# A change to a kernel

A Trainium2 kernel in Tile for eight cores. Each change is traced through the code before it is run; then its result is given, and at the end why.

## The inputs

From the reference program:

~~~python
D_MODEL = 1024
BATCH = 1
SEQ = 256
DEPTH = 2
GRID_W = 64
CTX_LEN = 256
HEAD_DIM = 64
HA = 4
DA = HEAD_DIM
HB = 8
KVB = 2
GB = HB // KVB
DH = HEAD_DIM
WINDOW = 128
BLOCK = 128
ROPE_BASE = 10000.0
N_EXPERTS = 16
N_GROUPS = 4
EXPERTS_PER_GROUP = N_EXPERTS // N_GROUPS
TOP_K = 2
D_EXPERT = 512
MOE_CHUNK = 128
EPS = 1e-6
NEG = -1e30
D_QA = HA * 2 * DA
D_VA = HA * 2 * DA
D_QB = HB * DH
D_KB = KVB * DH
D_IN = 2 * D_QA + D_VA + D_QB + 2 * D_KB
D_MIX_OUT = HA * 2 * DA + HB * DH
SPLITS = (D_QA, 2 * D_QA, 2 * D_QA + D_VA, 2 * D_QA + D_VA + D_QB, 2 * D_QA + D_VA + D_QB + D_KB)
kernel_name = "hybrid_diffattn_swa_moe_dit_block"
_drawn_inputs = setup_float32
def setup_float32(seed: int = 0) -> dict:
    key = jax.random.key(0)
    ks = jax.random.split(key, 20)
    def nrm(k, shape, s):
        return jax.random.normal(k, shape, jnp.float32) * s
    return {
        "x": nrm(ks[0], (BATCH, SEQ, D_MODEL), 1.0),
        "c": nrm(ks[1], (BATCH, D_MODEL), 1.0),
        "ctx": nrm(ks[2], (BATCH, CTX_LEN, D_MODEL), 1.0),
        "c_ctx": nrm(ks[3], (D_MODEL,), 1.0),
        "w_ada": nrm(ks[4], (DEPTH, D_MODEL, 6 * D_MODEL), 0.5 * D_MODEL ** -0.5),
        "b_ada": nrm(ks[5], (DEPTH, 6 * D_MODEL), 0.02),
        "norm_attn": 1.0 + nrm(ks[6], (DEPTH, D_MODEL), 0.05),
        "norm_ffn": 1.0 + nrm(ks[7], (DEPTH, D_MODEL), 0.05),
        "w_in": nrm(ks[8], (DEPTH, D_MODEL, D_IN), D_MODEL ** -0.5),
        "w_out": nrm(ks[9], (DEPTH, D_MIX_OUT, D_MODEL), D_MIX_OUT ** -0.5),
        "lambda_qk": nrm(ks[10], (DEPTH, 4, DA), 0.1),
        "subln": 1.0 + nrm(ks[11], (DEPTH, 2 * DA), 0.05),
        "sink": nrm(ks[12], (DEPTH, HB), 0.5),
        "w_router": nrm(ks[13], (D_MODEL, N_EXPERTS), D_MODEL ** -0.5),
        "b_router": nrm(ks[14], (N_EXPERTS,), 0.01),
        "w1": nrm(ks[15], (DEPTH, N_EXPERTS, D_MODEL, D_EXPERT), D_MODEL ** -0.5),
        "w3": nrm(ks[16], (DEPTH, N_EXPERTS, D_MODEL, D_EXPERT), D_MODEL ** -0.5),
        "w2": nrm(ks[17], (DEPTH, N_EXPERTS, D_EXPERT, D_MODEL), D_EXPERT ** -0.5),
        "norm_final": 1.0 + nrm(ks[18], (D_MODEL,), 0.05),
    }
def setup_float32(seed=0):
    import zlib
    import numpy as np
    out = dict(_drawn_inputs(seed))
    spreads = {}
    factors = {'lambda_qk': 3.661, 'sink': 24.006, 'subln': 2.9}
    for name, (base, spread) in spreads.items():
        noise = np.random.default_rng([zlib.crc32(name.encode()), seed]).standard_normal(out[name].shape)
        drawn = base * np.exp(spread * noise) if base else spread * noise
        out[name] = __import__('jax').numpy.asarray(drawn.astype(out[name].dtype))
    for name, factor in factors.items():
        out[name] = (out[name] * factor).astype(out[name].dtype)
    return out
def setup_inputs():
    return {k: jnp.asarray(v).astype(jnp.bfloat16) for k, v in setup_float32(0).items()}
~~~

## The kernel

This version passes the check below. Parts that the changes do not touch are left out, as marked.

~~~python
import math
import ml_dtypes
import numpy as np
import concourse.bass as bass
from concourse import mybir
ACT = mybir.ActivationFunctionType
ALU = mybir.AluOpType
AX = mybir.AxisListType
F32 = mybir.dt.float32
BF = mybir.dt.bfloat16
I32 = mybir.dt.int32
U32 = mybir.dt.uint32
GROUPS = [list(range(8))]
AXES = ("core_a", "core_b", "hbm")
EPS = 1e-6
NEG = -1e30
CAP = 128
# ... lines 18 to 28 left out
def _consts():
    p = np.arange(128)
    ident = np.eye(128, dtype=np.float32)
# ... lines 32 to 38 left out
    ones = np.ones((128, 128), np.float32)
    tau = np.arange(256)
    tok = 32 * ((tau % 128) // 16) + 16 * (tau // 128) + tau % 16
    mask = np.zeros((128, 2, 256), np.float32)
# ... lines 43 to 46 left out
    pos = np.where(((d % 64) // 32 == 0)[:, None], (tok // 64)[None, :], (tok % 64)[None, :]).astype(np.float32)
    ang = pos * inv[d % 16][:, None]
    cos, sin = np.cos(ang), np.sin(ang)
    sel = (p[:, None] % 16 == np.arange(16)[None, :]).astype(np.float32)
    iota = np.broadcast_to(np.arange(1, 129, dtype=np.float32), (128, 128))
    parts = dict(ident=ident, rot=rot, utri=utri, ones=ones, mask=mask.reshape(128, 512), cos=cos, sin=sin, sel=sel, iota=iota)
    off, cols = {}, 0
# ... lines 54 to 57 left out
def kernel(tc, ins, outs):
# ... lines 59 to 69 left out
    with es:
        cp = es.enter_context(tc.sbuf_pool(name="const", bufs=1))
        wp = es.enter_context(tc.sbuf_pool(name="weights", bufs=1))
        sb = es.enter_context(tc.sbuf_pool(name="work", bufs=1))
        wk = es.enter_context(tc.sbuf_pool(name="work2", bufs=2))
        ps = es.enter_context(tc.psum_pool(name="psum", bufs=1))
        def mm_ps(name):
            return ps.tile([128, 512], F32, tag="mm", bufs=5, name=name)
        def tr_ps(name):
            return ps.tile([128, 1024], BF, tag="tr", bufs=2, name=name)
        def sm_ps(name):
            return ps.tile([128, 128], F32, tag="sm", bufs=1, name=name)
        def gather(dst, dst_ap, src_ap, pattern, rearrange=False, **sizes):
            with tc.collective(replica_groups=GROUPS, shared_outs=[dst[:]], sems=1) as cc:
                (recv,) = cc.sems
                kw = dict(rearrange=pattern) if rearrange else dict(repeat=pattern)
                inc = cc.remote_dma_broadcast_einops(dst_ap, src_ap, remote_sem=recv, sizes=sizes or None, **kw)
                cc.wait_inc(recv, inc, acquire=[dst[:]])
        cTr = cp.tile([128, 2, 8], BF, name="cTr")
        sp.dma_start(out=cTr[:, 0, :], in_=ins["c"][0].rearrange("(p k) -> p k", p=128))
# ... lines 90 to 97 stand in the diff
                    ld.ins, after.ins.name, mybir.DependencyInfo(mybir.DependencyClass.Sync, mybir.DependencyReason.DATA),
                    reason="bulk load paced behind exchanges",
                )
        pieces = []
        def pump(n, after=None):
            for _ in range(min(n, len(pieces))):
                gated(pieces.pop(0)(), after)
        def load_ada(l):
            w = ins["w_ada"][l].rearrange("(p k) c -> p k c", k=8)
            def one(h):
                if l == 1 and h == 0:
                    wada.append(wp.tile([128, 8, 768], BF, tag="wada", bufs=1, name="wada1"))
                return sp.dma_start(out=wada[l][:, 2 * h:2 * h + 2, :], in_=w[:, 2 * h:2 * h + 2, :])
            for h in range(4):
                pieces.append(lambda h=h: one(h))
        load_ada(0)
        pump(4)
        xrow = sb.tile([64, 1024], BF, name="xrow")
        sp.dma_start(out=xrow[0:32, :], in_=ins["x"][0])
        sp.dma_start(out=xrow[32:64, :], in_=ins["ctx"][0])
        vrow = cp.tile([56, 128], BF, name="vrow")
# ... lines 119 to 133 left out
        brt = cp.tile([64, 16], BF, name="brt")
        pool.dma_start(out=brt[:], in_=ins["b_router"].partition_broadcast(64))
        rct = cp.tile([128, 32], F32, name="rct")
# ... lines 137 to 139 left out
        def cs(k):
            a, b = coff[k]
            return cst[:, a:b]
        ident, rot, utri, ones = cs("ident"), cs("rot"), cs("utri"), cs("ones")
        mask = cs("mask").rearrange("p (i k) -> p i k", i=2)
        pid = sp.partition_id()
        win, wout, wexp = [], [], []
        for l in range(2):
            win.append(wp.tile([128, 8, 448], BF, name=f"win{l}"))
# ... lines 149 to 159 left out
        def load_wout(l):
            w = ins["w_out"][l].rearrange("(k p) c -> p k c", p=128)
            wout.append(None)
            def one(h):
                if h == 0:
                    wout[l] = wp.tile([128, 8, 1024], BF, tag="wout", bufs=1, name=f"wout{l}")
                return sp.dma_start(out=wout[l][:, 2 * h:2 * h + 2, :], in_=w[:, 2 * h:2 * h + 2, :])
            for h in range(4):
                pieces.append(lambda h=h: one(h))
        def load_exp(l):
            d = {}
            wexp.append(d)
            def one(k, e, h):
                n = 4 if k == "w2" else 8
                if h == 0:
                    d[k, e] = wp.tile([128, n, 4096 // n], BF, tag="wexp", bufs=8, name=f"{k}_{l}_{e}")
                s = slice(h * n // 2, (h + 1) * n // 2)
                return sp.dma_start(out=d[k, e][:, s, :], in_=ins[k][l, e].rearrange("(k p) f -> p k f", p=128)[:, s, :])
            for k, e in (("w1", 0), ("w3", 0), ("w1", 1), ("w3", 1), ("w2", 0), ("w2", 1)):
                for h in range(2):
                    pieces.append(lambda k=k, e=e, h=h: one(k, e, h))
        load_win(0)
        pump(6)
        load_wout(0)
        load_exp(0)
        load_ada(1)
        load_win(1)
        load_wout(1)
        load_exp(1)
        t_ = tr_ps("vT_ps")
        pe.transpose(t_[:, 0:56], vrow[:], ident[0:56, 0:56])
# ... lines 191 to 201 stand in the diff
            pe.transpose(t_[:, k * 64:(k + 1) * 64], xrow[:, k * 128:(k + 1) * 128], ident[0:64, 0:64])
        dve.tensor_copy(xT[:].rearrange("p k r -> p (k r)"), t_[:, 0:512])
        wr = cp.tile([128, 8, 16], F32, name="wr")
# ... lines 205 to 210 stand in the diff
        dve.tensor_reduce(ls[:], lp[:].rearrange("p l j d -> p (l j) d"), AX.X, ALU.add)
        le = cp.tile([64, 4], F32, name="le")
        act.activation(le[:], ls[:], ACT.Exp)
        neglam, sublnT = [], []
        for l in range(2):
            lam_init = 0.8 - 0.6 * math.exp(-0.3 * l)
            t = cp.tile([64, 1], F32, name=f"neglam{l}")
            dve.scalar_tensor_tensor(out=t[:], in0=le[:, 2 * l + 1:2 * l + 2], scalar=-lam_init, in1=le[:, 2 * l:2 * l + 1], op0=ALU.add, op1=ALU.subtract)
            neglam.append(t)
            t = cp.tile([128, 1], F32, name=f"sublnT{l}")
# ... lines 221 to 227 stand in the diff
                    pe.matmul(p_[:, 2 * i:2 * i + 2], lhsT=wada[l][:, k, i * 128:(i + 1) * 128], rhs=cS[:, k, :], start=k == 0, stop=k == 7)
            own = sb.tile([128, 6, 2], F32, name=f"mod_own{l}")
            dve.tensor_tensor(
# ... lines 231 to 236 stand in the diff
            modv.append(v)
            for lst, c6, base in ((Aa, 1, 0), (Af, 4, 16)):
                t = sb.tile([128, 8, 2], F32, name=f"A{c6}_{l}")
# ... lines 240 to 298 stand in the diff
            t1 = wk.tile([128, 2, 256], F32, tag="f1", name="rope1")
            t2 = wk.tile([128, 2, 256], F32, tag="f2", name="rope2")
# ... lines 301 to 486 stand in the diff
            Sw = wk.tile([128, 4, 2, CAP], BF, tag="Sw", bufs=1, name="Sw")
            for t in range(ntl):
                for e in range(2):
                    j = 2 * t + e
# ... lines 491 to 533 stand in the diff
                        pe.matmul(p_[:], lhsT=u[:, f, :], rhs=W["w2", e][:, f, 512 * n:512 * n + 512], start=f == 0, stop=f == 3)
                    if n:
# ... lines 536 to 541 stand in the diff
                    for e in range(2):
                        pe.matmul(p_[:], lhsT=SwT[:, e, t, :], rhs=ysel[:, e, 512 * n:512 * n + 512], start=e == 0, stop=e == 1)
                    o = ysend[:, t, 512 * n:512 * n + 512]
                    if n:
# ... lines 546 to 569 stand in the diff
        for t in range(2):
            (sp if t else act).dma_start(out=ov[:, t], in_=fall[:, t, :])
~~~

## The check

Each version is built for the chip and then run in the instruction-level simulator with its race detector on. The run must end, and the outputs must be finite and agree with the reference within bounds. A version can fail by a data race, a semaphore race, a deadlock, NaN or inf, wrong values, a read of memory that it has not written, or a refusal by the build. The simulator fills memory that was never written with NaN and refuses most reads of bytes that still belong to an earlier tile. Tile gives a tile its slot at its first write; tiles of one tag take their slots in the order in which the code first writes them, while other ready work may be reordered; a deadlock over slots is found when the kernel is built. The race detector takes semaphore waits and drains, with what follows from them, as order. Queue order serves between TensorE's matmuls and transposes, except in the row-tile case below; on another engine it does not order a compute instruction's write after an earlier compute instruction's read, whatever the distance. It also counts as data races, when nothing orders them, two engines on one PSUM bank and 32-partition quadrant, reads included; two matmuls from different row tiles of one tiling mode into one bank and quadrant; and two Pool instructions in which different Q7 cores both read or both write the same 16 partitions, the cores being counted from each operand's start partition. A wait on an engine's compute instruction covers its earlier compute instructions. Most reads of SBUF or PSUM bytes last written under another tensor's name are refused, padding included.

## Change 1, to the kernel above

~~~diff
--- before.py
+++ after.py
@@ -90,8 +90,11 @@
         sp.dma_start(out=cTr[:, 1, :], in_=ins["c_ctx"].rearrange("(p k) -> p k", p=128))
         wada = []
         wada.append(wp.tile([128, 8, 768], BF, tag="wada", bufs=1, name="wada0"))
+        def actset(i):
+            act.add_instruction(mybir.InstLoadActFuncSet(act_func_set_id=i, name=nc.get_next_instruction_name(), engine=act.engine))
+        actset(6)
         epsb = cp.tile([128, 1], F32, name="epsb")
-        pool.memset(epsb[:], EPS)
+        dve.memset(epsb[:], EPS)
         def gated(ld, after):
             if after is not None:
                 tc.add_manual_dep(
@@ -191,11 +194,11 @@
         vT = cp.tile([128, 56], F32, name="vT")
         dve.tensor_copy(vT[:], t_[:, 0:56])
         cth = cp.tile([128, 2, 8], F32, name="cth")
-        act.activation(cth[:], cTr[:], ACT.Tanh, scale=0.5)
-        c1 = cp.tile([128, 2, 8], F32, name="c1")
-        dve.scalar_tensor_tensor(out=c1[:], in0=cth[:], scalar=1.0, in1=cTr[:], op0=ALU.add, op1=ALU.mult)
+        act.activation(cth[:], cTr[:], ACT.Exp, scale=-1.0)
+        dve.tensor_scalar(cth[:], cth[:], 1.0, None, ALU.add)
+        dve.reciprocal(cth[:], cth[:])
         cS = cp.tile([128, 8, 2], BF, name="cS")
-        dve.tensor_scalar(cS[:].rearrange("p k g -> p g k"), c1[:], 0.5, None, ALU.mult)
+        dve.tensor_tensor(cS[:].rearrange("p k g -> p g k"), cth[:], cTr[:], ALU.mult)
         xT = sb.tile([128, 8, 64], F32, name="xT")
         t_ = tr_ps("xT_ps")
         for k in range(8):
@@ -205,6 +208,8 @@
         pool.tensor_copy(wr[:], wrb[:])
         snf = cp.tile([128, 2], F32, name="snf")
         pool.tensor_copy(snf[:], snk[:])
+        brf = cp.tile([64, 16], F32, name="brf")
+        dve.scalar_tensor_tensor(out=brf[:], in0=rct[0:64, 0:16], scalar=-(2.0 ** -22), in1=brt[:], op0=ALU.mult, op1=ALU.add)
         lp = cp.tile([64, 2, 2, 64], F32, name="lp")
         dve.tensor_tensor(lp[:], lamr[:, :, 0::2, :], lamr[:, :, 1::2, :], ALU.mult)
         ls = cp.tile([64, 4], F32, name="ls")
@@ -221,7 +226,7 @@
             dve.tensor_scalar(t[:], vT[:, 52 + l:53 + l], 1.0 - lam_init, None, ALU.mult)
             sublnT.append(t)
         modv, Aa, Af = [], [], []
-        def ada(l):
+        def ada_mm(l):
             p_ = sm_ps(f"ada_ps{l}")
             for i in range(6):
                 for k in range(8):
@@ -231,6 +236,8 @@
                 own[:], p_[:, 0:12].rearrange("p (i g) -> p i g", g=2),
                 vT[:, 40 + 6 * l:46 + 6 * l].unsqueeze(2).to_broadcast([128, 6, 2]), ALU.add,
             )
+            return own
+        def ada_gather(l, own):
             full = sb.tile([128, 96], F32, name=f"mod{l}")
             gather(full, full[:].rearrange("p (r f) -> p r f", r=8), own[:].rearrange("p i g -> p (i g)"), "R p f -> S p R f")
             v = full[:].rearrange("p (c k g) -> p c k g", c=6, k=8)
@@ -240,59 +247,88 @@
                 g = vT[:, base + 8 * l:base + 8 * l + 8].unsqueeze(2).to_broadcast([128, 8, 2])
                 dve.scalar_tensor_tensor(out=t[:], in0=v[:, c6], scalar=1.0, in1=g, op0=ALU.add, op1=ALU.mult)
                 lst.append(t)
-        def rsqrt(dst, src_ps, n, scale, tagp):
-            n_ = src_ps.shape[0]
-            act.activation(dst, src_ps, ACT.Ln, scale=scale, bias=epsb[0:n_])
+        def rsqrt(dst, src_ps, scale):
+            act.activation(dst, src_ps, ACT.Ln, scale=scale, bias=epsb[0:src_ps.shape[0]])
             act.activation(dst, dst, ACT.Exp, scale=-0.5)
-        def xhat(nt):
-            xs = xT[:, :, 0:nt]
+        def ga(ap):
+            return ap.rearrange("p k (g a) -> p k g a", a=32)
+        def gb(v, ks, gs):
+            n, g = ks.stop - ks.start, gs.stop - gs.start
+            return v[:, ks, gs].unsqueeze(3).to_broadcast([128, n, g, 32])
+        def regions(nt, by_k):
+            if by_k or nt == 32:
+                return [(slice(4 * i, 4 * i + 4), slice(0, nt // 32)) for i in range(2)]
+            return [(slice(0, 8), slice(g, g + 1)) for g in range(2)]
+        def residual(parts, ys, gate, A, norm_ps, rows_ps=None):
+            tmp = wk.tile([128, 8, 64], F32, tag="tmp", bufs=1, name="tmp")
+            xA = wk.tile([128, 8, 64], F32, tag="xA", bufs=1, name="xA")
             sq = wk.tile([128, 8, 64], BF, tag="sq", name="sq")
-            act.activation(sq[:, :, 0:nt], xs, ACT.Square)
-            p_ = sm_ps("ss_ps")
+            for (ks, gs), y in zip(parts, ys):
+                s = slice(32 * gs.start, 32 * gs.stop)
+                if y is not None:
+                    dve.tensor_tensor(ga(tmp[:, ks, s]), ga(y), gb(gate, ks, gs), ALU.mult)
+                    dve.tensor_tensor(xT[:, ks, s], xT[:, ks, s], tmp[:, ks, s], ALU.add)
+                act.activation(sq[:, ks, s], xT[:, ks, s], ACT.Square)
+            for (ks, gs) in parts:
+                s = slice(32 * gs.start, 32 * gs.stop)
+                for k in range(ks.start, ks.stop):
+                    pe.matmul(norm_ps[:, s], lhsT=ones, rhs=sq[:, k, s], start=k == 0, stop=k == 7)
+            if rows_ps is not None:
+                n = 32 * parts[-1][1].stop
+                for k in range(8):
+                    pe.matmul(rows_ps[0:n], lhsT=sq[:, k, 0:n], rhs=ones[:, 0:1], start=k == 0, stop=k == 7)
+            for (ks, gs) in parts:
+                s = slice(32 * gs.start, 32 * gs.stop)
+                dve.tensor_tensor(ga(xA[:, ks, s]), ga(xT[:, ks, s]), gb(A, ks, gs), ALU.mult)
+            return xA
+        def warm(lhsT, n):
+            w_ps = mm_ps("warm_ps")
+            for _ in range(n):
+                pe.matmul(w_ps[0:lhsT.shape[-1], :], lhsT=lhsT, rhs=cs("mask"), start=True, stop=True)
+        def shift_rows(l, nt):
+            B = modv[l][:, 3]
+            bx = wk.tile([128, 8, 64], F32, tag="xA", bufs=1, name="bx")
+            pool.tensor_copy(ga(bx[:, :, 0:nt]), gb(B, slice(0, 8), slice(0, nt // 32)))
+            p_ = sm_ps("bw_ps")
             for k in range(8):
-                pe.matmul(p_[:, 0:nt], lhsT=ones, rhs=sq[:, k, 0:nt], start=k == 0, stop=k == 7)
-            rs = wk.tile([128, 64], F32, tag="rs", name="rs")
-            rsqrt(rs[:, 0:nt], p_[:, 0:nt], nt, 1.0 / 1024, "nr")
-            xn = wk.tile([128, 8, 64], F32, tag="xn", bufs=1, name="xn")
-            dve.tensor_tensor(xn[:, :, 0:nt], xs, rs[:, 0:nt].unsqueeze(1).to_broadcast([128, 8, nt]), ALU.mult)
-            return xn
-        def modulate(xn, A, B, nt):
-            h = wk.tile([128, 8, 64], BF, tag="h", name="h")
-            for g in range(nt // 32):
-                s = slice(32 * g, 32 * g + 32)
-                a = A[:, :, g].unsqueeze(2).to_broadcast([128, 8, 32])
-                b = B[:, :, g].unsqueeze(2).to_broadcast([128, 8, 32])
-                dve.tensor_tensor(xn[:, :, s], xn[:, :, s], a, ALU.mult)
-                dve.tensor_tensor(h[:, :, s], xn[:, :, s], b, ALU.add)
-            return h
-        def add_gated(y_ps, gate, nt):
-            y = y_ps[:].rearrange("p (k r) -> p k r", k=8)
-            tmp = wk.tile([128, 8, 64], F32, tag="tmp", bufs=1, name="tmp")
-            for g in range(nt // 32):
-                s = slice(32 * g, 32 * g + 32)
-                b = gate[:, :, g].unsqueeze(2).to_broadcast([128, 8, 32])
-                dve.tensor_tensor(tmp[:, :, s], y[:, :, s], b, ALU.mult)
-                dve.tensor_tensor(xT[:, :, s], xT[:, :, s], tmp[:, :, s], ALU.add)
+                pe.matmul(p_[0:nt, 0:16], lhsT=bx[:, k, 0:nt], rhs=wr[:, k, :], start=k == 0, stop=k == 7)
+            bw = sb.tile([64, 16], F32, tag="Lbw", name=f"bw{l}")
+            dve.tensor_copy(bw[0:nt], p_[0:nt, 0:16])
+            bb = wk.tile([128, 8, 64], BF, tag="bb", bufs=1, name="bb")
+            pool.tensor_copy(bb[:, :, 0:nt], bx[:, :, 0:nt])
+            r_ps = tr_ps("br_ps")
+            for k in range(8):
+                pe.transpose(r_ps[0:nt, 128 * k:128 * k + 128], bb[:, k, 0:nt], ident)
+            brow = sb.tile([64, 1024], BF, tag="Lbrow", name=f"brow{l}")
+            act.copy(brow[0:nt, :], r_ps[0:nt, :])
+            return brow, bw
         def attention(l, h):
             nq = 4 if l == 0 else 2
             hT = sb.tile([128, 8, 512], BF, tag="hT", name=f"hT{l}")
             gather(hT, hT[:], h[:].rearrange("p k r -> p (k r)"), "R p f -> S p R f")
+            shifted = shift_rows(l, 16 * nq)
+            warm(h[:, 0, :], 8)
             hv = hT[:].rearrange("p r (k t a) -> p r k t a", k=8, t=4)
             qk = sb.tile([128, 2, 512], BF, tag="Lqk", name=f"qk{l}")
+            def proj(p_, c0, n, nt):
+                for k in range(8):
+                    pe.matmul(
+                        p_[0:n, 0:128 * nt].rearrange("p (t r a) -> p t r a", t=nt, r=8), lhsT=win[l][:, k, c0:c0 + n],
+                        rhs=hv[:, :, k, 0:nt, :].rearrange("p r t a -> p t r a"), start=k == 0, stop=k == 7,
+                    )
             for m in range(2):
                 nt = nq if m == 0 else 4
                 p_ = mm_ps(f"qk_ps{m}")
-                for k in range(8):
-                    pe.matmul(
-                        p_[:, 0:128 * nt].rearrange("p (t r a) -> p t r a", t=nt, r=8), lhsT=win[l][:, k, 128 * m:128 * m + 128],
-                        rhs=hv[:, :, k, 0:nt, :].rearrange("p r t a -> p t r a"), start=k == 0, stop=k == 7,
-                    )
+                proj(p_, 128 * m, 128, nt)
                 if m == 0:
                     ev = act.activation(qk[:, 0, 0:128 * nt], p_[:, 0:128 * nt], ACT.Copy, scale=0.125)
                     pump(2 if l == 0 else 1, ev)
                 else:
                     dve.tensor_copy(qk[:, 1, :], p_[:])
             v = sb.tile([128, 4, 192], BF, tag="Lv", name=f"v{l}")
+            vT_ = sb.tile([128, 2, 512], BF, tag="LvT", name=f"vTt{l}")
+            va_ps = mm_ps("va_ps")
+            proj(va_ps, 256, 128, 4)
             rp = mm_ps("rot_ps")
             for m in range(2):
                 pe.matmul(rp[:, 256 * m:256 * m + 256], lhsT=rot, rhs=qk[:, m, 0:256], start=True, stop=True)
@@ -301,186 +337,222 @@
             cosb = cs("cos").unsqueeze(1).to_broadcast([128, 2, 256])
             sinb = cs("sin").unsqueeze(1).to_broadcast([128, 2, 256])
             pool.tensor_tensor(t1[:], qk[:, :, 0:256], cosb, ALU.mult)
+            act.copy(vT_[:, 0, :], va_ps[:])
+            vb_ps = mm_ps("vb_ps")
+            proj(vb_ps, 384, 64, 4)
             dve.tensor_tensor(t2[:], rp[:].rearrange("p (m c) -> p m c", m=2), sinb, ALU.mult)
             ev = dve.tensor_tensor(qk[:, :, 0:256], t1[:], t2[:], ALU.add)
             pump(2 if l == 0 else 1, ev)
-            vT_ = sb.tile([128, 2, 512], BF, tag="LvT", name=f"vTt{l}")
-            for m, n in ((0, 128), (1, 64)):
-                p_ = mm_ps("v_ps")
-                for k in range(8):
-                    pe.matmul(
-                        p_[0:n].rearrange("p (t r a) -> p t r a", t=4, r=8), lhsT=win[l][:, k, 256 + 128 * m:256 + 128 * m + n],
-                        rhs=hv[:, :, k, :, :].rearrange("p r t a -> p t r a"), start=k == 0, stop=k == 7,
-                    )
-                act.copy(vT_[0:n, m, :], p_[0:n])
+            act.copy(vT_[0:64, 1, :], vb_ps[0:64])
+            snd = sb.tile([128, 4, 128], BF, tag="Lsnd", name=f"snd{l}")
+            snd2 = sb.tile([128, 4, 64], BF, tag="Lsnd2", name=f"snd2{l}")
+            items = [(0, t) for t in range(nq)] + [(1, t) for t in range(nq)]
+            st = {}
+            def scores(i):
+                b, t = items[i]
+                rows = slice(64 * b, 64 * b + 64)
+                k0, nk = (0, 4) if t < 2 else (2, 2)
+                cols = slice(128 * k0, 128 * (k0 + nk))
+                s_ps = mm_ps("s_ps")
+                sv = s_ps[:, 0:128 * nk]
+                masked = b == 1 and t < 2
+                pe.matmul(sv, lhsT=qk[rows, 0, 128 * t:128 * t + 128], rhs=qk[rows, 1, cols], start=True, stop=not masked)
+                if masked:
+                    pe.matmul(s_ps[:, 0:256], lhsT=ident, rhs=mask[:, t, :], start=False, stop=True)
+                negm = wk.tile([128, 1], F32, tag="negm", bufs=4, name="negm")
+                if b == 0:
+                    dve.tensor_reduce(negm[:], sv, AX.X, ALU.max, negate=True)
+                else:
+                    mx = wk.tile([128, 1], F32, tag="mx", bufs=4, name="mx")
+                    dve.tensor_reduce(mx[:], sv, AX.X, ALU.max)
+                    dve.tensor_scalar(negm[:], mx[:], snf[:, l:l + 1], -1.0, ALU.max, ALU.mult)
+                st[i] = dict(b=b, t=t, k0=k0, nk=nk, sv=sv, negm=negm)
+            def expo(i):
+                d = st[i]
+                n = 128 * d["nk"]
+                d["P"] = wk.tile([128, 512], BF, tag="P", bufs=3, name="P")
+                d["sm"] = wk.tile([128, 1], F32, tag="sum", bufs=4, name="sum")
+                ev = act.activation(d["P"][:, 0:n], d["sv"], ACT.Exp, bias=d["negm"][:], accum_out=d["sm"][:])
+                pump(1 if l == 0 else 2, ev)
+                if d["b"] == 1:
+                    d["se"] = wk.tile([128, 1], F32, tag="se", bufs=4, name="se")
+                    act.activation(d["se"][:], snf[:, l:l + 1], ACT.Exp, bias=d["negm"][:])
+            def flip(i):
+                d = st[i]
+                n = 128 * d["nk"]
+                pt_ps = tr_ps("pt_ps")
+                for k in range(d["nk"]):
+                    pe.transpose(pt_ps[:, 128 * k:128 * k + 128], d["P"][:, 128 * k:128 * k + 128], ident)
+                d["PT"] = wk.tile([128, 512], BF, tag="PT", bufs=3, name="PT")
+                if i % 2 == 0:
+                    dve.tensor_copy(d["PT"][:, 0:n], pt_ps[:, 0:n])
+                else:
+                    act.copy(d["PT"][:, 0:n], pt_ps[:, 0:n])
+            def values(i):
+                d = st[i]
+                b, t = d["b"], d["t"]
+                rinv = wk.tile([128, 1], F32, tag="rinv", bufs=4, name="rinv")
+                if b == 1:
+                    dve.tensor_tensor(d["sm"][:], d["sm"][:], d["se"][:], ALU.add)
+                dve.reciprocal(rinv[:], d["sm"][:])
+                o_ps = mm_ps("o_ps")
+                vc = slice(0, 128) if b == 0 else slice(128, 192)
+                for k in range(d["nk"]):
+                    pe.matmul(o_ps[:, vc], lhsT=d["PT"][:, 128 * k:128 * k + 128], rhs=v[:, d["k0"] + k, vc], start=k == 0, stop=k == d["nk"] - 1)
+                dve.tensor_scalar((snd if b == 0 else snd2)[:, t, :], o_ps[:, vc], rinv[:], None, ALU.mult)
+            scores(0)
+            scores(1)
             vt_ps = tr_ps("vt_ps")
             for t in range(4):
                 pe.transpose(vt_ps[:, 192 * t:192 * t + 128], vT_[:, 0, 128 * t:128 * t + 128], ident)
                 pe.transpose(vt_ps[:, 192 * t + 128:192 * t + 192], vT_[0:64, 1, 128 * t:128 * t + 128], ident[0:64, 0:64])
-            dve.tensor_copy(v[:].rearrange("p t c -> p (t c)"), vt_ps[:, 0:768])
-            snd = sb.tile([128, 4, 128], BF, tag="Lasend", name=f"asend{l}")
-            snd2 = sb.tile([128, 4, 64], BF, tag="Lasend2", name=f"asend2{l}")
-            order = (2, 3, 0, 1) if l == 0 else (0, 1)
-            for t in order:
-                k0 = 0 if t < 2 else 2
-                nk = 4 - k0
-                cols = slice(128 * k0, 512)
-                o_ps = mm_ps("o_ps")
-                for b in range(2):
-                    rows = slice(64 * b, 64 * b + 64)
-                    s_ps = mm_ps("s_ps")
-                    sv = s_ps[:, 0:128 * nk]
-                    masked = b == 1 and t < 2
-                    pe.matmul(sv, lhsT=qk[rows, 0, 128 * t:128 * t + 128], rhs=qk[rows, 1, cols], start=True, stop=not masked)
-                    if masked:
-                        pe.matmul(s_ps[:, 0:256], lhsT=ident, rhs=mask[:, t, :], start=False, stop=True)
-                    negm = wk.tile([128, 1], F32, tag="negm", bufs=4, name="negm")
-                    sm = wk.tile([128, 1], F32, tag="sum", bufs=4, name="sum")
-                    P = wk.tile([128, 512], BF, tag="P", bufs=3, name="P")
-                    if b == 0:
-                        dve.tensor_reduce(negm[:], sv, AX.X, ALU.max, negate=True)
-                    else:
-                        mx = wk.tile([128, 1], F32, tag="mx", bufs=4, name="mx")
-                        dve.tensor_reduce(mx[:], sv, AX.X, ALU.max)
-                        dve.tensor_scalar(negm[:], mx[:], snf[:, l:l + 1], -1.0, ALU.max, ALU.mult)
-                    ev = act.activation(P[:, 0:128 * nk], sv, ACT.Exp, bias=negm[:], accum_out=sm[:])
-                    pump(1 if l == 0 else 2, ev)
-                    if b == 1:
-                        se = wk.tile([128, 1], F32, tag="se", bufs=4, name="se")
-                        act.activation(se[:], snf[:, l:l + 1], ACT.Exp, bias=negm[:])
-                        dve.tensor_tensor(sm[:], sm[:], se[:], ALU.add)
-                    rinv = wk.tile([128, 1], F32, tag="rinv", bufs=4, name="rinv")
-                    dve.reciprocal(rinv[:], sm[:])
-                    pt_ps = tr_ps("pt_ps")
-                    for k in range(nk):
-                        pe.transpose(pt_ps[:, 128 * k:128 * k + 128], P[:, 128 * k:128 * k + 128], ident)
-                    PT = wk.tile([128, 512], BF, tag="PT", bufs=3, name="PT")
-                    if b == 0:
-                        dve.tensor_copy(PT[:, 0:128 * nk], pt_ps[:, 0:128 * nk])
-                    else:
-                        act.copy(PT[:, 0:128 * nk], pt_ps[:, 0:128 * nk])
-                    vc = slice(0, 128) if b == 0 else slice(128, 192)
-                    for k in range(nk):
-                        pe.matmul(o_ps[:, vc], lhsT=PT[:, 128 * k:128 * k + 128], rhs=v[:, k0 + k, vc], start=k == 0, stop=k == nk - 1)
-                    dve.tensor_scalar((snd if b == 0 else snd2)[:, t, :], o_ps[:, vc], rinv[:], None, ALU.mult)
+            expo(0)
+            act.copy(v[:].rearrange("p t c -> p (t c)"), vt_ps[:, 0:768])
+            n = len(items)
+            for i in range(n):
+                if i + 2 < n:
+                    scores(i + 2)
+                if i + 1 < n:
+                    expo(i + 1)
+                flip(i)
+                if i >= 1:
+                    values(i - 1)
+            values(n - 1)
             nr = 16 * nq
             rec = sb.tile([64, 8, 128], BF, tag="Larecv", name=f"arecv{l}")
             rec2 = sb.tile([64, 8, 64], BF, tag="Larecv2", name=f"arecv2{l}")
             pat = "R (S a) t c -> S (t a) R c"
             with tc.collective(replica_groups=GROUPS, shared_outs=[rec[:], rec2[:]], sems=2) as cc:
                 i0 = cc.remote_dma_broadcast_einops(rec[0:nr], snd[:, 0:nq, :], remote_sem=cc.sems[0], rearrange=pat, sizes=dict(a=16))
+                cc.wait_inc(cc.sems[0], i0, acquire=[rec[:]])
                 i1 = cc.remote_dma_broadcast_einops(rec2[0:nr], snd2[:, 0:nq, :], remote_sem=cc.sems[1], rearrange=pat, sizes=dict(a=16))
-                cc.wait_inc(cc.sems[0], i0, acquire=[rec[:]])
                 cc.wait_inc(cc.sems[1], i1, acquire=[rec2[:]])
-            d = wk.tile([64, 4, 128], F32, tag="f1", name="dd")
+            d = wk.tile([64, 4, 128], BF, tag="dd", bufs=1, name="dd")
             dve.scalar_tensor_tensor(out=d[0:nr], in0=rec[0:nr, 1::2, :], scalar=neglam[l][0:nr], in1=rec[0:nr, 0::2, :], op0=ALU.mult, op1=ALU.add)
-            dsq = wk.tile([64, 4, 128], F32, tag="f2", name="dsq")
-            act.activation(dsq[0:nr], d[0:nr], ACT.Square)
-            ss = wk.tile([64, 4], F32, tag="dss", name="dss")
-            dve.tensor_reduce(ss[0:nr], dsq[0:nr], AX.X, ALU.add)
-            rs = wk.tile([64, 4], F32, tag="drs", name="drs")
-            rsqrt(rs[0:nr], ss[0:nr], 4, 1.0 / 128, f"dr{l}")
-            dn = wk.tile([64, 4, 128], BF, tag="dn", bufs=1, name="dn")
-            dve.tensor_tensor(dn[0:nr], d[0:nr], rs[0:nr].unsqueeze(2).to_broadcast([nr, 4, 128]), ALU.mult)
             mix_ps = tr_ps("mix_ps")
             mixT = wk.tile([128, 8, 64], BF, tag="mixT", bufs=1, name="mixT")
             mv = mix_ps[:, 0:512].rearrange("p (k r) -> p k r", k=8)
             for j in range(4):
-                pe.transpose(mv[:, 4 + j, 0:nr], rec2[0:nr, 2 * j:2 * j + 2, :].rearrange("p j c -> p (j c)"), ident[0:nr, 0:nr])
+                pe.transpose(mv[:, j, 0:nr], d[0:nr, j, :], ident[0:nr, 0:nr])
+            dsq = wk.tile([128, 4, 64], BF, tag="dsq", bufs=1, name="dsq")
+            act.activation(dsq[:, :, 0:nr], mv[:, 0:4, 0:nr], ACT.Square)
+            ds_ps = mm_ps("ds_ps")
+            dsv = ds_ps[:, 0:256].rearrange("p (j r) -> p j r", j=4)[:, :, 0:nr]
+            pe.matmul(dsv, lhsT=ones, rhs=dsq[:, :, 0:nr], start=True, stop=True)
+            rs = wk.tile([128, 4, 64], F32, tag="drs", bufs=1, name="drs")
+            rsqrt(rs[:, :, 0:nr], dsv, 1.0 / 128)
+            dve.scalar_tensor_tensor(out=mixT[:, 0:4, 0:nr], in0=mv[:, 0:4, 0:nr], scalar=sublnT[l][:], in1=rs[:, :, 0:nr], op0=ALU.mult, op1=ALU.mult)
+            mix2 = tr_ps("mix2")
+            mv2 = mix2[:, 0:256].rearrange("p (k r) -> p k r", k=4)
             for j in range(4):
-                pe.transpose(mv[:, j, 0:nr], dn[0:nr, j, :], ident[0:nr, 0:nr])
-            act.copy(mixT[:, 4:8, 0:nr], mv[:, 4:8, 0:nr])
-            dve.tensor_scalar(mixT[:, 0:4, 0:nr], mv[:, 0:4, 0:nr], sublnT[l][:], None, ALU.mult)
-            y_ps = mm_ps("oy_ps")
-            yv = y_ps[:].rearrange("p (k r) -> p k r", k=8)
-            for c in range(8):
-                for k in range(8):
-                    pe.matmul(yv[:, c, 0:nr], lhsT=wout[l][:, k, 128 * c:128 * c + 128], rhs=mixT[:, k, 0:nr], start=k == 0, stop=k == 7)
-            add_gated(y_ps, modv[l][:, 2], nr)
-        def route(xn, B, nt):
-            hf = wk.tile([128, 8, 64], F32, tag="tmp", bufs=1, name="hf")
-            for g in range(nt // 32):
-                s = slice(32 * g, 32 * g + 32)
-                pool.tensor_tensor(hf[:, :, s], xn[:, :, s], B[:, :, g].unsqueeze(2).to_broadcast([128, 8, 32]), ALU.add)
+                pe.transpose(mv2[:, j, 0:nr], rec2[0:nr, 2 * j:2 * j + 2, :].rearrange("p j c -> p (j c)"), ident[0:nr, 0:nr])
+            act.copy(mixT[:, 4:8, 0:nr], mv2[:, :, 0:nr])
+            ys = []
+            for hh in range(2):
+                y_ps = mm_ps("oy_ps")
+                yv = y_ps[:, 0:256].rearrange("p (k r) -> p k r", k=4)
+                for c in range(4):
+                    for k in (4, 5, 6, 7, 0, 1, 2, 3):
+                        pe.matmul(yv[:, c, 0:nr], lhsT=wout[l][:, k, 512 * hh + 128 * c:512 * hh + 128 * c + 128], rhs=mixT[:, k, 0:nr], start=k == 4, stop=k == 3)
+                ys.append(yv[:, :, 0:nr])
+            return ys, shifted
+        def route(xA, rsr, bw, nt):
             p_ = sm_ps("rt_ps")
             for k in range(8):
-                pe.matmul(p_[0:nt, 0:16], lhsT=hf[:, k, 0:nt], rhs=wr[:, k, :], start=k == 0, stop=k == 7)
+                pe.matmul(p_[0:nt, 0:16], lhsT=xA[:, k, 0:nt], rhs=wr[:, k, :], start=k == 0, stop=k == 7)
             def tl(n, w, dt=F32):
                 return wk.tile([64, w], dt, tag=n, name=n)
             s, sbb = tl("r_s", 16), tl("r_sb", 16)
-            act.activation(s[0:nt], p_[0:nt, 0:16], ACT.Exp, scale=-1.0)
+            dve.scalar_tensor_tensor(out=s[0:nt], in0=p_[0:nt, 0:16], scalar=rsr[0:nt], in1=bw[0:nt], op0=ALU.mult, op1=ALU.add)
+            act.activation(s[0:nt], s[0:nt], ACT.Exp, scale=-1.0)
+            actset(0)
             dve.tensor_scalar(s[0:nt], s[0:nt], 1.0, None, ALU.add)
             dve.reciprocal(s[0:nt], s[0:nt])
-            dve.tensor_tensor(sbb[0:nt], s[0:nt], brt[0:nt], ALU.add)
+            dve.tensor_tensor(sbb[0:nt], s[0:nt], brf[0:nt], ALU.add)
             s4 = sbb[0:nt].rearrange("p (g e) -> p g e", g=4)
             pr = wk.tile([64, 4, 6], F32, tag="r_pr", name="r_pr")
             dve.tensor_tensor(pr[0:nt, :, 0:3], s4[:, :, 0:3], s4[:, :, 1:4], ALU.add)
             dve.tensor_tensor(pr[0:nt, :, 3:5], s4[:, :, 0:2], s4[:, :, 2:4], ALU.add)
             dve.tensor_tensor(pr[0:nt, :, 5:6], s4[:, :, 0:1], s4[:, :, 3:4], ALU.add)
-            gs = tl("r_gs", 8)
-            pool.memset(gs[0:nt, 4:8], NEG)
-            dve.tensor_reduce(gs[0:nt, 0:4], pr[0:nt], AX.X, ALU.max)
-            g8, gi, gf = tl("r_g8", 8), tl("r_gi", 8, U32), tl("r_gf", 1)
-            dve.max(g8[0:nt], gs[0:nt])
-            dve.max_index(gi[0:nt], g8[0:nt], gs[0:nt])
-            dve.tensor_copy(gf[0:nt], gi[0:nt, 0:1])
-            mk = tl("r_mk", 16)
-            dve.tensor_scalar(mk[0:nt], rct[0:nt, 16:32], gf[0:nt], NEG, ALU.not_equal, ALU.mult)
-            dve.tensor_tensor(mk[0:nt], mk[0:nt], sbb[0:nt], ALU.add)
-            v8, vi, vf = tl("r_v8", 8), tl("r_vi", 8, U32), tl("r_vf", 2)
+            gs, gm = tl("r_gs", 4), tl("r_gm", 1)
+            dve.tensor_reduce(gs[0:nt], pr[0:nt], AX.X, ALU.max)
+            dve.tensor_reduce(gm[0:nt], gs[0:nt], AX.X, ALU.max)
+            mk4, mk = tl("r_mk4", 4), tl("r_mk", 16)
+            dve.tensor_scalar(mk4[0:nt], gs[0:nt], gm[0:nt], NEG, ALU.is_lt, ALU.mult)
+            dve.tensor_tensor(mk[0:nt].rearrange("p (g e) -> p g e", g=4), s4, mk4[0:nt].unsqueeze(2).to_broadcast([nt, 4, 4]), ALU.add)
+            v8 = tl("r_v8", 8)
             dve.max(v8[0:nt], mk[0:nt])
-            dve.max_index(vi[0:nt], v8[0:nt], mk[0:nt])
-            dve.tensor_copy(vf[0:nt], vi[0:nt, 0:2])
-            oh = tl("r_oh", 16)
-            dve.tensor_scalar(oh[0:nt], rct[0:nt, 0:16], vf[0:nt, 0:1], None, ALU.is_equal)
-            dve.scalar_tensor_tensor(out=oh[0:nt], in0=rct[0:nt, 0:16], scalar=vf[0:nt, 1:2], in1=oh[0:nt], op0=ALU.is_equal, op1=ALU.add)
             w, ws = tl("r_w", 16), tl("r_ws", 1)
-            dve.tensor_tensor(w[0:nt], oh[0:nt], s[0:nt], ALU.mult)
+            dve.scalar_tensor_tensor(out=w[0:nt], in0=mk[0:nt], scalar=v8[0:nt, 1:2], in1=s[0:nt], op0=ALU.is_ge, op1=ALU.mult)
             dve.tensor_reduce(ws[0:nt], w[0:nt], AX.X, ALU.add)
             dve.reciprocal(ws[0:nt], ws[0:nt])
             cmb = tl("r_cmb", 16)
             dve.tensor_scalar(cmb[0:nt], w[0:nt], ws[0:nt], None, ALU.mult)
             return cmb
-        def moe(l, h, xn, B):
+        def moe(l, ys, shifted):
             nt = 64 if l == 0 else 32
             ntl = nt // 16
+            brow, bw = shifted
+            parts = regions(nt, True)
+            n_ps = sm_ps("ss_ps")
+            xA = residual(parts, ys, modv[l][:, 2], Af[l], n_ps[:, 0:64], n_ps[:, 64:65])
+            rsr = wk.tile([64, 1], F32, tag="rsr", name="rsr")
+            rsqrt(rsr[0:nt], n_ps[0:nt, 64:65], 1.0 / 1024)
+            xb = wk.tile([128, 8, 64], BF, tag="h", name="xb")
+            for ks, gs in parts:
+                act.copy(xb[:, ks, 0:nt], xA[:, ks, 0:nt])
             r_ps = tr_ps("row_ps")
             rows = sb.tile([64, 1024], BF, tag="Lrows", name=f"rows{l}")
             for k in range(8):
-                pe.transpose(r_ps[0:nt, 128 * k:128 * k + 128], h[:, k, 0:nt], ident)
-            act.copy(rows[0:nt, 0:512], r_ps[0:nt, 0:512])
-            dve.tensor_copy(rows[0:nt, 512:1024], r_ps[0:nt, 512:1024])
+                pe.transpose(r_ps[0:nt, 128 * k:128 * k + 128], xb[:, k, 0:nt], ident)
+            for i in range(2):
+                c = slice(512 * i, 512 * i + 512)
+                dve.scalar_tensor_tensor(out=rows[0:nt, c], in0=r_ps[0:nt, c], scalar=rsr[0:nt], in1=brow[0:nt, c], op0=ALU.mult, op1=ALU.add)
             hrow = sb.tile([128, 4, 1024], BF, tag="hrow", name=f"hrow{l}")
             gather(hrow, hrow[:, 0:ntl, :], rows[0:nt], "R (t a) c -> S (R a) t c", a=16)
-            cmb = route(xn, B, nt)
+            cmb = route(xA, rsr, bw, nt)
             wme = sb.tile([128, 4, 2], F32, tag="Lwme", name=f"wme{l}")
             gather(wme, wme[:, 0:ntl, :], cmb[0:nt], "R (t a) (S e) -> S (R a) t e", rearrange=True, a=16, e=2)
+            warm(xb[:, 0, 0:nt], 8)
             n2 = 2 * ntl
             wv = wme[:, 0:ntl, :].rearrange("p t e -> p (t e)")
-            mf = sb.tile([128, 8], F32, tag="Lmf", name=f"mf{l}")
             mb = sb.tile([128, 8], BF, tag="Lmb", name=f"mb{l}")
-            dve.tensor_scalar(mf[:, 0:n2], wv, 0.0, None, ALU.is_gt)
-            dve.tensor_copy(mb[:, 0:n2], mf[:, 0:n2])
+            dve.tensor_scalar(mb[:, 0:n2], wv, 0.0, None, ALU.is_gt)
             wh = sb.tile([128, 8], F32, tag="Lwh", name=f"wh{l}")
-            dve.tensor_scalar(wh[:, 0:n2], wv, 0.5, None, ALU.mult)
             pp = sm_ps("pos_ps")
             pe.matmul(pp[:, 0:n2], lhsT=utri, rhs=mb[:, 0:n2], start=True, stop=False)
             for j in range(1, ntl):
                 pe.matmul(pp[:, 2 * j:n2], lhsT=ones, rhs=mb[:, 0:n2 - 2 * j], start=False, stop=j == ntl - 1)
+            dve.tensor_scalar(wh[:, 0:n2], wv, 0.5, None, ALU.mult)
             pos = sb.tile([128, 8], F32, tag="Lpos", name=f"pos{l}")
-            dve.scalar_tensor_tensor(out=pos[:, 0:n2], in0=pp[:, 0:n2], scalar=1.0, in1=mf[:, 0:n2], op0=ALU.add, op1=ALU.mult)
+            dve.scalar_tensor_tensor(out=pos[:, 0:n2], in0=pp[:, 0:n2], scalar=1.0, in1=mb[:, 0:n2], op0=ALU.add, op1=ALU.mult)
             ysend = sb.tile([128, 4, 1024], BF, tag="ysend", name=f"ysend{l}")
             moe_block(l, ntl, hrow, pos, wh, ysend, 0)
+            actset(6)
+            own = ada_mm(1) if l == 0 else None
+            yrecv = sb.tile([128, 4, 1024], BF, tag="hT", name=f"yrecv{l}")
+            with tc.collective(replica_groups=GROUPS, shared_outs=[yrecv[:, 0:2], yrecv[:, 2:4]], sems=2) as cc:
+                incs = []
+                for g in range(ntl // 2):
+                    t = slice(2 * g, 2 * g + 2)
+                    incs.append(cc.remote_dma_broadcast_einops(
+                        yrecv[:, t, :], ysend[:, t, :], remote_sem=cc.sems[g], rearrange="R (S a) t c -> S (R a) t c", sizes=dict(a=16)))
+                for g in range(ntl // 2):
+                    cc.wait_inc(cc.sems[g], incs[g], acquire=[yrecv[:, 2 * g:2 * g + 2]])
             if l == 0:
-                ada(1)
-            yrecv = sb.tile([128, 4, 1024], BF, tag="hT", name=f"yrecv{l}")
-            gather(yrecv, yrecv[:, 0:ntl, :], ysend[:, 0:ntl, :], "R (S a) t c -> S (R a) t c", rearrange=True, a=16)
-            y_ps = mm_ps("my_ps")
-            yv = y_ps[:].rearrange("p (k r) -> p k r", k=8)
-            for t in range(ntl):
-                for k in range(8):
-                    pe.matmul(yv[:, k, 16 * t:16 * t + 16], lhsT=yrecv[:, t, 128 * k:128 * k + 128], rhs=cs("sel"), start=True, stop=True)
-            add_gated(y_ps, modv[l][:, 5], nt)
+                ada_gather(1, own)
+            parts = regions(nt, False)
+            ys = []
+            for ks, gs in parts:
+                y_ps = mm_ps("my_ps")
+                nk, n = ks.stop - ks.start, 32 * (gs.stop - gs.start)
+                yv = y_ps[:, 0:nk * n].rearrange("p (k r) -> p k r", k=nk)
+                for t in range(2 * gs.start, 2 * gs.stop):
+                    for k in range(ks.start, ks.stop):
+                        o = 16 * (t - 2 * gs.start)
+                        pe.matmul(yv[:, k - ks.start, o:o + 16], lhsT=yrecv[:, t, 128 * k:128 * k + 128], rhs=cs("sel"), start=True, stop=True)
+                ys.append(yv)
+            return parts, ys
         def moe_block(l, ntl, hrow, pos, wh, ysend, b):
             W = wexp[l]
             S = wk.tile([128, 4, 2, CAP], BF, tag="S", bufs=1, name="S")
@@ -491,43 +563,51 @@
                     dve.tensor_scalar(S[:, t, e, :], cs("iota"), pos[:, j:j + 1], None, ALU.is_equal)
                     pool.tensor_scalar(Sw[:, t, e, :], cs("iota"), pos[:, j:j + 1], wh[:, j:j + 1], ALU.is_equal, ALU.mult)
             hs = wk.tile([128, 8, 2, CAP], BF, tag="hs", bufs=1, name="hs")
-            for k2 in range(4):
-                p_ = mm_ps("hs_ps")
+            hp = [mm_ps(f"hs_ps{k2}") for k2 in range(4)]
+            order = [(t, k2) for t in range(ntl) for k2 in (0, 1)] + [(t, k2) for k2 in (2, 3) for t in range(ntl)]
+            for t, k2 in order:
                 for kk in range(2):
                     k = 2 * k2 + kk
-                    for t in range(ntl):
-                        pe.matmul(p_[:, 256 * kk:256 * kk + 256], lhsT=hrow[:, t, 128 * k:128 * k + 128], rhs=S[:, t].rearrange("p e c -> p (e c)"), start=t == 0, stop=t == ntl - 1)
-                o = hs[:, 2 * k2:2 * k2 + 2].rearrange("p k e c -> p (k e c)")
-                if k2 % 2:
-                    ev = act.copy(o, p_[:])
-                else:
-                    ev = dve.tensor_copy(o, p_[:])
-                if l == 0:
-                    pump(2, ev)
-                elif k2 == 0:
-                    pump(99, ev)
+                    pe.matmul(hp[k2][:, 256 * kk:256 * kk + 256], lhsT=hrow[:, t, 128 * k:128 * k + 128], rhs=S[:, t].rearrange("p e c -> p (e c)"), start=t == 0 and kk == 0, stop=t == ntl - 1 and kk == 1)
+                if t == ntl - 1:
+                    o = hs[:, 2 * k2:2 * k2 + 2].rearrange("p k e c -> p (k e c)")
+                    if k2 == 3:
+                        act.copy(o[:, 0:256], hp[k2][:, 0:256])
+                        ev = dve.tensor_copy(o[:, 256:512], hp[k2][:, 256:512])
+                    elif k2 % 2:
+                        ev = act.copy(o, hp[k2][:])
+                    else:
+                        ev = dve.tensor_copy(o, hp[k2][:])
+                    if l == 0:
+                        pump(2, ev)
+                    elif k2 == 0:
+                        pump(99, ev)
             SwT = wk.tile([128, 2, 4, 128], BF, tag="SwT", bufs=1, name="SwT")
             ysel = wk.tile([128, 2, 1024], BF, tag="ysel", bufs=1, name="ysel")
-            for e in range(2):
-                a_ps, b_ps = mm_ps("a_ps"), mm_ps("b_ps")
-                for nm, q_ in (("w1", a_ps), ("w3", b_ps)):
-                    for f in range(4):
-                        for k in range(8):
-                            pe.matmul(q_[:, CAP * f:CAP * f + CAP], lhsT=W[nm, e][:, k, 128 * f:128 * f + 128], rhs=hs[:, k, e, :], start=k == 0, stop=k == 7)
+            def up(nm, e):
+                q_ = mm_ps(nm + "_ps")
+                for f in range(4):
+                    for k in range(8):
+                        pe.matmul(q_[:, CAP * f:CAP * f + CAP], lhsT=W[nm, e][:, k, 128 * f:128 * f + 128], rhs=hs[:, k, e, :], start=k == 0, stop=k == 7)
+                return q_
+            def glu(e, a_ps, b_ps):
                 th = wk.tile([128, 512], F32, tag="f1", name="th")
                 ev = act.activation(th[:], a_ps[:], ACT.Tanh, scale=0.5)
-                if l == 0 and e == 0:
-                    pump(8, ev)
-                elif l == 0:
-                    pump(4, ev)
+                if l == 0:
+                    pump(8 if e == 0 else 4, ev)
                 u1 = wk.tile([128, 512], F32, tag="f2", name="u1")
                 dve.scalar_tensor_tensor(out=u1[:], in0=th[:], scalar=1.0, in1=a_ps[:], op0=ALU.add, op1=ALU.mult)
                 u = wk.tile([128, 4, CAP], BF, tag="u", name="u")
-                dve.tensor_tensor(u[:].rearrange("p f c -> p (f c)"), u1[:], b_ps[:], ALU.mult)
+                for i in range(2):
+                    c = slice(256 * i, 256 * i + 256)
+                    dve.tensor_tensor(u[:].rearrange("p f c -> p (f c)")[:, c], u1[:, c], b_ps[:, c], ALU.mult)
+                return u
+            def weights_t(e):
                 st = tr_ps("swt_ps")
                 for t in range(ntl):
                     pe.transpose(st[:, 128 * t:128 * t + 128], Sw[:, t, e, :], ident)
                 act.copy(SwT[:, e, 0:ntl, :].rearrange("p t c -> p (t c)"), st[:, 0:128 * ntl])
+            def down(e, u):
                 for n in range(2):
                     p_ = mm_ps("ys_ps")
                     for f in range(4):
@@ -536,6 +616,16 @@
                         act.copy(ysel[:, e, 512 * n:512 * n + 512], p_[:])
                     else:
                         dve.tensor_copy(ysel[:, e, 512 * n:512 * n + 512], p_[:])
+            a0 = up("w1", 0)
+            b0 = up("w3", 0)
+            u0 = glu(0, a0, b0)
+            a1 = up("w1", 1)
+            weights_t(0)
+            down(0, u0)
+            b1 = up("w3", 1)
+            u1_ = glu(1, a1, b1)
+            weights_t(1)
+            down(1, u1_)
             for t in range(ntl):
                 for n in range(2):
                     p_ = mm_ps("yt_ps")
@@ -546,24 +636,39 @@
                         act.copy(o, p_[:])
                     else:
                         dve.tensor_copy(o, p_[:])
-        ada(0)
+        def shape_h(parts, ys, l):
+            n_ps = sm_ps("ss_ps")
+            gate = modv[l - 1][:, 5] if l else None
+            xA = residual(parts, ys, gate, Aa[l], n_ps[:, 0:64])
+            rs = wk.tile([128, 64], F32, tag="rs", name="rs")
+            rsqrt(rs[:], n_ps[:, 0:64], 1.0 / 1024)
+            h = wk.tile([128, 8, 64], BF, tag="h", name="h")
+            hb = wk.tile([128, 8, 64], BF, tag="hb", bufs=1, name="hb")
+            for ks, gs in regions(64, True):
+                n = ks.stop - ks.start
+                dve.tensor_tensor(hb[:, ks, :], xA[:, ks, :], rs[:].unsqueeze(1).to_broadcast([128, n, 64]), ALU.mult)
+                dve.tensor_tensor(ga(h[:, ks, :]), ga(hb[:, ks, :]), gb(modv[l][:, 0], ks, gs), ALU.add)
+            return h
+        ada_gather(0, ada_mm(0))
+        parts, ys = regions(64, True), [None, None]
         for l in range(2):
-            xn = xhat(64)
-            h = modulate(xn, Aa[l], modv[l][:, 0], 64)
-            attention(l, h)
-            nt = 64 if l == 0 else 32
-            xn = xhat(nt)
-            h = modulate(xn, Af[l], modv[l][:, 3], nt)
-            moe(l, h, xn, modv[l][:, 3])
-        xn = xhat(32)
-        f = wk.tile([128, 8, 64], BF, tag="h", name="fin")
-        dve.tensor_tensor(f[:, :, 0:32], xn[:, :, 0:32], vT[:, 32:40].unsqueeze(2).to_broadcast([128, 8, 32]), ALU.mult)
+            h = shape_h(parts, ys, l)
+            ys, shifted = attention(l, h)
+            parts, ys = moe(l, ys, shifted)
+        n_ps = sm_ps("ss_ps")
+        nf = vT[:, 32:40].unsqueeze(2)
+        xA = residual(parts, ys, modv[1][:, 5], nf, n_ps[:, 0:64], n_ps[:, 64:65])
+        rsr = wk.tile([64, 1], F32, tag="rsr", name="rsr")
+        rsqrt(rsr[0:32], n_ps[0:32, 64:65], 1.0 / 1024)
+        xb = wk.tile([128, 8, 64], BF, tag="h", name="xb")
+        for ks, gs in parts:
+            act.copy(xb[:, ks, 0:32], xA[:, ks, 0:32])
         r_ps = tr_ps("fin_ps")
         for k in range(8):
-            pe.transpose(r_ps[0:32, 128 * k:128 * k + 128], f[:, k, 0:32], ident)
+            pe.transpose(r_ps[0:32, 128 * k:128 * k + 128], xb[:, k, 0:32], ident)
         frow = sb.tile([32, 1024], BF, name="frow")
-        act.copy(frow[:, 0:512], r_ps[0:32, 0:512])
-        dve.tensor_copy(frow[:, 512:1024], r_ps[0:32, 512:1024])
+        act.activation(frow[:, 0:512], r_ps[0:32, 0:512], ACT.Copy, scale=rsr[0:32])
+        dve.tensor_scalar(frow[:, 512:1024], r_ps[0:32, 512:1024], rsr[0:32], None, ALU.mult)
         fall = sb.tile([128, 4, 1024], BF, tag="hrow", name="fall")
         gather(fall, fall[:, 0:2, :], frow[:], "R (t a) c -> S (R a) t c", a=16)
         ov = outs[0][0].rearrange("(r t a) c -> r t a c", r=8, t=2)
~~~

### Trace

1. Hunks in order.
- Prologue: `actset` adds ACT table-load instructions. `epsb` is memset by DVE.
- SiLU of c: now exp, add, reciprocal, multiply. `c1` is gone.
- `brf` [64,16] is new.
- `ada` splits into `ada_mm` (tag sm) and `ada_gather`.
- `xhat`/`modulate`/`add_gated` become `residual`, `warm` and `shift_rows` (tags xA, tmp, sq, bb, Lbrow, Lbw, mm, sm, tr).
- Attention: V projections move, and an item pipeline replaces the nested loops. The first receive is waited on before the second send. The sub-norm is done after the transpose (dd, dsq, drs), and the output is two mm tiles.
- Router: comparison against the second maximum replaces index lookup.
- MoE: rows use `rsr` and `brow`, the return exchange uses two semaphores, and output regions are new.
- `moe_block`: four hs banks, reordered experts, split GLU multiply.
- Tail: `shape_h` and a row-scaled final.

2. SiLU: `Exp, scale=-1.0`, `+1`, `reciprocal`, then `cth*cTr` gives c·sigmoid(c). The old form gave 0.5(1+tanh(c/2))c, which is equal. The reads are on written tiles in SBUF. Inputs near ±4 keep exp finite.

3. Could a wrong activation table produce wrong values? The Trainium skill (ScalarE: Activation LUTs) says a missing function writes wrong results, but also that a compiler pass places a load before every activation needing one. The added loads carry no data operand. Acceptance of the set numbers by the builder is not decided by printed lines, so some risk remains.

4. `residual`, regions at nt 64 by k: parts (0:4, g 0:2), (4:8, g 0:2). `norm_ps[:, 0:64]` gets k=0 with start, then 1 to 3, then 4 to 7 with stop: one group. At parts by g (0:8, 0:1), (0:8, 1:2), columns 0:32 finish before columns 32:64 start. `rows_ps` writes column 64 of the same bank afterwards. Does its start flag harm the norm? It clears bits, not data (skill, PSUM), and the norm groups are complete. n is 64 or 32; the output [n,1] matches lhsT `sq[:, k, 0:n]`.

5. Shapes: `ga(y)` on [128,4,64] gives [128,4,2,32], matching `gb(gate, 0:4, 0:2)`. In layer 1, y is [128,4,32] and becomes [128,4,1,32]. After `moe(0)`, yv is [128,8,32] with t=0,1 then t=2,3, o=0,16. After `moe(1)`, regions(32, False) falls to by-k, and yv is [128,4,32] with index `k - ks.start` 0..3. The final `nf` is [128,8,1] with gs 0:1. In the `shape_h` of layer 0 `tmp` is never written, but neither is it read.

6. `shift_rows`: `bx` shares tag xA, bufs 1. The earlier xA is last read by the `hb` multiply, already traced before the gather, so it can be released. `bx` is read by eight fp32 matmuls and the Pool copy to `bb`; the next xA comes in `moe`. Pool instructions start at partition 0 with the same cores. bw and brow are written on rows 0:nt and read on rows 0:nt.

7. PSUM slots in attention (mm=5, tr=2, sm=1). `warm_ps` is written only by PE and has no reader, so it can be released after the eighth matmul. It uses K=128, as do the following projections. For item i: scores(i+2), expo(i+1), flip(i), values(i-1). Live score tiles are i+1 and i+2, plus one o_ps. At i=0: scores 2, expo 1, flip 0. Middle i=3: scores 5, expo 4, flip 3, values 2. At i=7: flip 7, values 6, then values 7. P needs 2 of 3, PT 2 of 3, sum and se 3 of 4. No older tile waits on a later first write. b=0 and b=1 use row tiles 0 and 64; is one bank shared without order? Each s_ps bank is freed only after DVE and ACT reads, so reuse goes through their waits.

8. Layer 0 has eight items with k0=0, nk=4 for t<2 and k0=2, nk=2 otherwise. Layer 1 has four. `v` is copied before flip(0); the first `values` follows. snd and snd2 columns 0:nq are all written before sending.

9. Exchange: every core sends snd and waits sems[0], then sends snd2 and waits sems[1]. The first send on each core needs nothing from the second, so no cycle forms. Different semaphores keep the counts apart.

10. Sub-norm: transposing `d[0:nr, j, :]` puts 128 features on partitions; `ones` sums them, so rs has the right value in every partition. `dsv` at nr=32 has row stride 64 and is 4×32 columns in one bank. `scalar_tensor_tensor` has one PSUM tensor input (`mv`), with `rs` in SBUF. mix_ps and mix2 fill the two tr slots. Output k order 4..7, 0..3 starts at 4 and stops at 3.

11. Router: logit = rsr·(xA·wr) + B·wr, algebraically the old value. Non-best groups become -1e30. `v8[:,1:2]` with is_ge keeps two entries. Equal scores would keep three, but `brf` subtracts 2^-22 times what the former use of `rct[0:16]` implies is the expert index. The maximum offset, 3.6e-6, would matter only on a near tie. The s rows remain unshifted, so the weights are right.

12. MoE rows: r_ps·rsr + brow is (xA·rs)+B. mb holds 0/1 exactly in bf16, so pos is unchanged.

13. hs accumulation: in bank 0, t=0 kk=0 has start=True on columns 0:256; kk=1 has start=False on 256:512. Does kk=1 add to stale data? The first start cleared the whole bank, so it overwrites; t=1..3 add, and stop falls at t=3, kk=1. A second start would have lost the first half, but there is none. All 128 partitions are written. Four hp tiles fit in five slots. Layer 1 ends at t=1.

14. Experts: a0, b0, a1 are live together; glu(0) frees a0 and b0, then ys tiles and b1 follow. The u halves 0:256 and 256:512 cover everything. Pump counts in layer 0 are 4+8, then 8+8+4, the former counts; w2 pieces come in the hs pumps, before `down`. wout0's four pieces come before its use.

15. Return exchange: layer 0 sends t 0:2 and 2:4 on separate semaphores and waits both before the matmuls. Layer 1 has ntl//2=1, so `yrecv[:, 2:4]` and sems[1] are declared but unused; readers touch only t=0,1. Whether the builder objects is not shown. `ada_gather(1)` follows `ada_mm(1)`, with its result read in the next `shape_h`.

16. Space: new tiles (xA, bb, hb, brow, drs and smaller) add several KiB less the removed xn and dn. The printed weights take about 108 KiB, so room remains.

17. No fault follows from the printed lines. The riskiest new access is the shared-bank hs accumulation, closed by `start=t == 0 and kk == 0`. The unused layer 1 shared output and manual table loads are the remaining uncertainty. A pass is expected.

Verdict before the run: it passes the check (chance of passing: 77 in 100).

### Result

The version passed the check.

## Why change 1 passed

A near version read memory that it had not written, or went out of bounds:

~~~text
concourse.bass_interp.WorkerFailure: Worker process crashed during simulation: 1 (exit code 1), 2 (exit code 1), 4 (exit code 1), 7 (exit code 1), 8 (exit code 1)
Worker 1 raised RuntimeError: Attempt to read data for sbuf tensor xb_1578 (id: 214) accessed memory that's potentially conflicting with
- xb_709 (line 501, id: 117)
(The other workers' errors are in this exception's `raised`, and on stderr.)
~~~

From that version to this one:

~~~diff
--- before.py
+++ after.py
@@ -282,8 +282,8 @@
                 dve.tensor_tensor(ga(xA[:, ks, s]), ga(xT[:, ks, s]), gb(A, ks, gs), ALU.mult)
             return xA
-        def warm(rhs, n):
+        def warm(lhsT, n):
             w_ps = mm_ps("warm_ps")
             for _ in range(n):
-                pe.matmul(w_ps[:, 0:rhs.shape[-1]], lhsT=ident, rhs=rhs, start=True, stop=True)
+                pe.matmul(w_ps[0:lhsT.shape[-1], :], lhsT=lhsT, rhs=cs("mask"), start=True, stop=True)
         def shift_rows(l, nt):
             B = modv[l][:, 3]
@@ -308,5 +308,5 @@
             gather(hT, hT[:], h[:].rearrange("p k r -> p (k r)"), "R p f -> S p R f")
             shifted = shift_rows(l, 16 * nq)
-            warm(h[:].rearrange("p k r -> p (k r)"), 8)
+            warm(h[:, 0, :], 8)
             hv = hT[:].rearrange("p r (k t a) -> p r k t a", k=8, t=4)
             qk = sb.tile([128, 2, 512], BF, tag="Lqk", name=f"qk{l}")
@@ -514,5 +514,5 @@
             wme = sb.tile([128, 4, 2], F32, tag="Lwme", name=f"wme{l}")
             gather(wme, wme[:, 0:ntl, :], cmb[0:nt], "R (t a) (S e) -> S (R a) t e", rearrange=True, a=16, e=2)
-            warm(xb[:].rearrange("p k r -> p (k r)")[:, 0:8 * nt], 512 // nt)
+            warm(xb[:, 0, 0:nt], 8)
             n2 = 2 * ntl
             wv = wme[:, 0:ntl, :].rearrange("p t e -> p (t e)")
~~~

The easiest place to break was the `warm` read of `xb` in layer 1. There `nt` is 32, and `act.copy(xb[:, ks, 0:nt], xA[:, ks, 0:nt])` writes columns 0:32 of each of the eight 64-column rows.

The near version passed the flattened tile cut to `0:8 * nt`, which is 0:256. Those columns are k = 0..3 with all 64 columns each, so half of them (32:64 of each k) were never written under this name. In layer 0 `nt` is 64 and the same slice is fully written.

The message names `xb_1578` against `xb_709`. These fit the layer 1 and layer 0 tiles: tag `h` has two slots and is first written as h, xb, h, xb, and then by the final `xb`, which `warm` never reads.

The passing version reads `warm(xb[:, 0, 0:nt], 8)`: 32 columns, all written. `warm` uses it as `lhsT`, and `w_ps[0:lhsT.shape[-1], :]` shrinks to 32 rows. The moving operand is `cs("mask")`, a constant 512 columns wide.

The deciding rule comes from the check and the message: most reads of bytes still holding another tile's data are refused, this matmul's among them. The value is unused, but the read is still refused.

The trace in hindsight. The forecast was right, but no step checked the extent of `warm(xb[:, 0, 0:nt], 8)`. Step 7 treats only `warm_ps` and K=128.

Step 9 is false: "waits sems[0], then sends snd2". `cc.wait_inc` declares the count and holds later accesses of `rec`; the second send reads `snd2` and writes `rec2`, so it is not held. Step 1 repeats this. Step 15's "waits both before the matmuls" is the same error: each `wait_inc` there acquires only its own two-column slice of `yrecv`, so the matmuls on t = 0 and 1 wait for `sems[0]` alone.

Step 13: "A second start would have lost the first half". Only its t=0 term would be lost, because t=1 would overwrite it.

Step 16: "about 108 KiB". The printed weights are 14336 + 16384 + 12288 + 65536 = 108544 bytes, or 106 KiB.

Step 14 rests on the left-out `load_win` pieces. The pass settles the doubts in steps 3 and 15 for this check; the chip was not run.

To carry over. When an added read flattens a tile that is only partly written for some sizes, list the flat columns at the smallest size and match them with the writes under that tile's name. Do this even for a warm-up matmul whose result nobody reads.
